# A change to a kernel

A Trainium2 kernel in raw Bass. Each change is traced through the code before it is run; then its result is given, and at the end why.

## The inputs

From the reference program:

~~~python
D_MODEL = 2048
BATCH = 1
SEQ = 256
DEPTH = 1
N_MIXERS = 4
Q_BLOCK = 128
EPS = 1e-6
FOX_HEADS = 16
FOX_HEAD_DIM = D_MODEL // FOX_HEADS
LRU_WIDTH = 2688
LRU_BLOCKS = 16
LRU_BLOCK_DIM = LRU_WIDTH // LRU_BLOCKS
CONV_WIDTH = 4
LRU_C = 8.0
SB_HEADS = 16
SB_HEAD_DIM = D_MODEL // SB_HEADS
MLSTM_HEADS = 4
MLSTM_QK_DIM = D_MODEL // 2 // MLSTM_HEADS
MLSTM_V_DIM = D_MODEL // MLSTM_HEADS
MLSTM_CHUNK = 64
MLSTM_M_INIT = -1e30
D_FF = 4 * D_MODEL
N_ATT_HEADS = 8
HEAD_DIM = 128
ATT_WIDTH = N_ATT_HEADS * HEAD_DIM
MOBA_BLOCK = 256
MOBA_TOPK = 3
Q_CHUNK = 128
N_SGU_GROUPS = 8
SGU_GROUP_DIM = 128
SGU_WIDTH = N_SGU_GROUPS * SGU_GROUP_DIM
SGU_CHUNK = 128
IN_SPLITS = (ATT_WIDTH, ATT_WIDTH, ATT_WIDTH, ATT_WIDTH,
             SGU_WIDTH, SGU_WIDTH, SGU_WIDTH,
             D_MODEL, D_MODEL)
IN_WIDTH = 4 * ATT_WIDTH + 3 * SGU_WIDTH + 2 * D_MODEL
NEG_INF = -1e30
_drawn_inputs = setup_inputs
def setup_inputs(seed=0):
    out = dict(first_inputs(seed))
    for name, value in second_inputs(seed + 1).items():
        if name != "x":
            out[name + "_2"] = value
    return out
def setup_inputs(seed=0):
    import zlib
    import numpy as np
    out = dict(_drawn_inputs(seed))
    spreads = {}
    factors = {'norm_g_2': 8.0,
     'q_norm_g_2': 25.024,
     'k_norm_g_2': 26.042,
     'sgu_norm_g_2': 27.012,
     'b_spatial_2': 4.703}
    for name, (base, spread) in spreads.items():
        noise = np.random.default_rng([zlib.crc32(name.encode()), seed]).standard_normal(out[name].shape)
        drawn = base * np.exp(spread * noise) if base else spread * noise
        out[name] = __import__('jax').numpy.asarray(drawn.astype(out[name].dtype))
    for name, factor in factors.items():
        out[name] = (out[name] * factor).astype(out[name].dtype)
    return out
~~~

## The kernel

This version passes the check below. Parts that the changes do not touch are left out, as marked.

~~~python
from contextlib import ExitStack
import concourse.bass as bass
from concourse import mybir
ALU = mybir.AluOpType
ACT = mybir.ActivationFunctionType
AX = mybir.AxisListType
F32 = mybir.dt.float32
F32R = mybir.dt.float32r
P = 128
TOK = 256
NT = TOK // P
D = 2048
KT = D // P
FOX_HEADS = 16
MOBA_HEADS = 8
FF_GROUPS = 4
CHUNK = 1024
RING = 4
TILE_CHUNKS = 2
GROUP_CHUNKS = 8
GROUP_COLS = 512
EPS = 1e-6
SCALE = float(P) ** -0.5
NEG = -1e30
GELU_CUBE = 0.044715
GELU_SCALE = 0.7978845608028654
CLOCK_STEPS = 22
TURNED_BLOCKS = [(0, 2), (2, 4), (4, 6), (6, 8), (8, 12), (12, 16)]
HALVED_CHUNKS = 2
PHASES = [("fox_v", 32), ("fox_qk", 64), ("fox_out", 32), ("mlp", 256), ("qkv", 64), ("sgu_uz", 48),
          ("gates", 64), ("proj_b", 16), ("proj_a", 16), ("out", 32)]
FIRST = {}
for _name, _n in PHASES:
    FIRST[_name] = sum(n for m, n in PHASES[:len(FIRST)])
N_CHUNKS = sum(n for _, n in PHASES)
HEAD_CHUNKS = 16
HEAD_TILES = 8
TILES_BEFORE = {"fox_qk": 0, "mlp": 32, "sgu_uz": 88, "gates": 112}
GROUPS_BEFORE = {"fox_v": 0, "fox_out": 4, "mlp_head": 8, "mlp": 10, "qkv": 26, "gates": 34, "proj_b": 42,
                 "proj_a": 46, "out": 50}
RES_ADDS = [(0, 0, 256), (0, 256, 512), (0, 512, 1024), (1, 0, 512), (1, 512, 1024), (0, 1024, 1536),
            (1, 1024, 1536), (0, 1536, 2048), (1, 1536, 2048)]
def adds_before(tokens, upto):
    return 1 + max(n for n, (t, _, end) in enumerate(RES_ADDS) if t in tokens and end <= upto)
def norm_step(s):
    return ((0,), s) if s < 4 else ((1,), s - 4) if s < 8 else ((0, 1), s - 4)
def step_count(norm, s):
    return 12 * norm - 4 + s if norm else s
def one(ap, index):
    if isinstance(index, int):
        return ap[:, index, :]
    return ap[:, bass.ds(index, 1), :].rearrange("p a n -> p (a n)")
def build(nc, stream, x, x_turned, fox_w_f, fox_b_f, norm_rows, norm_cols, w_spatial, b_spatial, head_cols, out):
    fox_scratch = nc.dram_tensor("cum_rows", (FOX_HEADS, TOK), F32, kind="Internal").ap()
    with ExitStack() as ctx:
        def sb(name, shape, dt=F32):
            return ctx.enter_context(nc.sbuf_tensor(name, shape, dt))
        def sem(name):
            return ctx.enter_context(nc.semaphore(name))
        raw = sb("raw", [P, RING, CHUNK])
        w_hi = sb("w_hi", [P, RING, CHUNK], F32R)
        w_lo = sb("w_lo", [P, RING, CHUNK], F32R)
        res = sb("res", [P, NT, D])
# ... lines 64 to 140 left out
        bank = [ctx.enter_context(nc.psum_tensor(f"bank{n}", [P, 512], F32)) for n in range(8)]
# ... lines 142 to 148 left out
        def turn_bank(s):
            return bank[(6, 7, 0, 1)[s % 4]]
        def turn_cols(norm, s, k):
            width = P * len(norm_step(s)[0])
            return turn_bank(s)[:, k * width:(k + 1) * width]
        def norm_source(norm, s, k):
            return turn_cols(norm, s, k) if norm else x_feat[:, 2 * s + k, :]
        def norm_gain(norm, kt):
            return cols[:, norm, kt:kt + 1] if norm else first_cols[:, kt:kt + 1]
        def step_tokens(norm, s):
            return slice(0, TOK) if norm == 0 or s >= 8 else slice((s // 4) * P, (s // 4 + 1) * P)
        raw_landed = [sem(f"raw_landed{n}") for n in range(RING)]
        hi_ready = sem("hi_ready")
        lo_ready = sem("lo_ready")
        chunk_done = sem("chunk_done")
        half_group_done = sem("half_group_done")
        tile_taken = [sem("tile_taken0"), sem("tile_taken1")]
        group_taken = [sem("group_taken0"), sem("group_taken1")]
        cols_in = sem("cols_in")
        hcols_in = sem("hcols_in")
        x_feat_in = [sem(f"x_feat_in{n}") for n in range(len(TURNED_BLOCKS))]
        res_in = [sem(f"res_in{n}") for n in range(4)]
        first_landed = [sem(f"first_landed{n}") for n in range(2 * HALVED_CHUNKS)]
        first_x = sem("first_x")
        first_hi = sem("first_hi")
        first_lo = sem("first_lo")
        fox_in = sem("fox_in")
        rowg_in = sem("rowg_in")
        sgu_in = sem("sgu_in")
        w_s_ready = sem("w_s_ready")
        consts_made = sem("consts_made")
        tri_made = sem("tri_made")
        scale_made = sem("scale_made")
        sumsq_ready = sem("sumsq_ready")
        mean_ready = sem("mean_ready")
        var_ready = sem("var_ready")
        rstd_ready = sem("rstd_ready")
        post_var = sem("post_var")
        post_ready = sem("post_ready")
        post_mean = sem("post_mean")
        rstd_sq_ready = sem("rstd_sq_ready")
        diag_ready = sem("diag_ready")
        rows_done = sem("rows_done")
# ... lines 192 to 290 left out
        def _(sp):
            def load(c, slot):
                sp.dma_start(raw[:, slot, :],
                             stream[bass.ds(c, 1), :, :].rearrange("a p n -> p (a n)")
                             if not isinstance(c, int) else stream[c, :, :]).then_inc(raw_landed[slot], 16)
            x_rows = x[0].rearrange("(t p) n -> p t n", p=P)
            def load_res(n):
                block_cols = slice(n * GROUP_COLS, (n + 1) * GROUP_COLS)
                sp.dma_start(res[:, :, block_cols], x_rows[:, :, block_cols]).then_inc(res_in[n], 16)
            def load_turned(n):
                k0, k1 = TURNED_BLOCKS[n]
                here = slice(4096 + k0 * TOK if n else 4080, 4096 + k1 * TOK)
                there = slice(16 + k0 * TOK if n else 0, 16 + k1 * TOK)
                sp.dma_start(gate_flat[:, here], x_turned[:, there]).then_inc(x_feat_in[n], 16)
            def load_half(c, half):
                half_cols = slice(half * GROUP_COLS, (half + 1) * GROUP_COLS)
                sp.dma_start(raw[:, c, half_cols], stream[c, :, half_cols]).then_inc(first_landed[2 * c + half], 16)
            load_turned(0)
            load_half(0, 1)
            load_turned(1)
            load_half(1, 0)
            load_half(1, 1)
            load_turned(2)
            load(2, 2)
            load_turned(3)
            load(3, 3)
            load_turned(4)
            load_turned(5)
            for j in range(1, 3):
                for slot in range(RING):
                    sp.wait_ge(lo_ready, j * RING + (slot + 1 - RING))
                    load(j * RING + slot, slot)
                    if (j, slot) in ((1, 2), (1, 3), (2, 0), (2, 1)):
                        load_res(4 * j + slot - 6)
            with sp.Fori(3, N_CHUNKS // RING) as j:
                for slot in range(RING):
                    sp.wait_ge(lo_ready, j * RING + (slot + 1 - RING))
                    load(j * RING + slot, slot)
            for n in range(4):
                for t in range(NT):
                    sp.wait_ge(out_ready, n * NT + t + 1)
                    cols_n = slice(n * GROUP_COLS, (n + 1) * GROUP_COLS)
                    sp.dma_start(out[0, t * P:(t + 1) * P, cols_n], group_sum[:, t, cols_n]).then_inc(stored, 16)
            sp.wait_ge(stored, 16 * 4 * NT)
        @block.tensor
        def _(pe):
            def feature_tile(c, slot, taken, b):
                pe.wait_ge(tile_taken[b], taken + 1)
                for half in range(TILE_CHUNKS):
                    pe.wait_ge(hi_ready, c + (half + 1))
                    for k in range(8):
                        pe.matmul(tile_sum[b][:, :], w_hi[:, slot + half, k * P:(k + 1) * P],
                                  h_both[:, 8 * half + k, :], start=half == 0 and k == 0, stop=False)
                for half in range(TILE_CHUNKS):
                    pe.wait_ge(lo_ready, c + (half + 1))
                    for k in range(8):
                        mm = pe.matmul(tile_sum[b][:, 0:TOK], w_lo[:, slot + half, k * P:(k + 1) * P],
                                       h_both[:, 8 * half + k, 0:TOK], start=False, stop=half == 1 and k == 7)
                    mm.then_inc(chunk_done, 1)
            def group_chunk(c, slot, j, dst, x_hi, x_lo, chunks=GROUP_CHUNKS, k0=0):
                pe.wait_ge(lo_ready, c + 1)
                last = j == chunks - 1
# ... lines 353 to 355 left out
                for k, t in steps:
                    w = slice(k * GROUP_COLS, (k + 1) * GROUP_COLS)
                    tt = slice(t * P, (t + 1) * P)
                    parts = ((x_hi, w_hi), (x_lo, w_hi), (x_hi, w_lo))
                    for n, (xt, wt) in enumerate(parts):
                        mm = pe.matmul(dst[t][:, :], xt[:, k0 + 2 * j + k, tt], wt[:, slot, w],
                                       start=j == 0 and k == 0 and n == 0, stop=last and k == 1 and n == 2)
                    if last and k == 1 and t == 0:
                        mm.then_inc(half_group_done, 1)
                mm.then_inc(chunk_done, 1)
            def half_chunk(c, slot, j, dst, x_hi, x_lo, t, between={}):
                pe.wait_ge(lo_ready, c + 1)
                tt = slice(t * P, (t + 1) * P)
                for k in range(2):
                    if k in between:
                        between[k]()
                    w = slice(k * GROUP_COLS, (k + 1) * GROUP_COLS)
                    parts = ((x_hi, w_hi), (x_lo, w_hi), (x_hi, w_lo))
                    for n, (xt, wt) in enumerate(parts):
                        mm = pe.matmul(dst[t][:, :], xt[:, 2 * j + k, tt], wt[:, slot, w],
                                       start=j == 0 and k == 0 and n == 0,
                                       stop=j == GROUP_CHUNKS - 1 and k == 1 and n == 2)
                if t == 1:
                    mm.then_inc(chunk_done, 1)
                elif j == GROUP_CHUNKS - 1:
                    mm.then_inc(half_group_done, 1)
            def group(c, g, taken, x_hi, x_lo, before={}, after={}):
                pe.wait_ge(group_taken[g], taken + 1)
                for j in range(GROUP_CHUNKS):
                    if j in before:
                        before[j]()
                    group_chunk(c + j, j % RING, j, group_bank[g], x_hi, x_lo)
                    if j in after:
                        after[j]()
            def group_pair(c, taken, x_hi, x_lo, before={}, after={}):
                group(c, 0, taken, x_hi, x_lo, before, after)
                group(c + GROUP_CHUNKS, 1, taken, x_hi, x_lo)
            def keep_clock(n):
                for _ in range(n):
                    pe.transpose(tile_sum[1][:, 0:P], ident[:, :], ident[:, :])
            def opening_chunk(j):
                def products(k, xt, wt, first=False):
                    w = slice(k * GROUP_COLS, (k + 1) * GROUP_COLS)
                    for t in range(NT):
                        mm = pe.matmul(group_bank[0][t][:, :], xt[:, 2 * j + k, t * P:(t + 1) * P], wt[:, j, w],
                                       start=first, stop=False)
                    return mm
                if j < HALVED_CHUNKS:
                    for k in range(2):
                        pe.wait_ge(xt_hi, 2 * j + k + 1)
                        pe.wait_ge(first_hi, 2 * j + k + 1)
                        products(k, h_hi, w_hi, j == 0 and k == 0)
                        if j == 0 and k == 0:
                            pe.wait_ge(first_x, 1)
                        else:
                            pe.wait_ge(h_ready, j + 1)
                        products(k, h_lo, w_hi)
                        pe.wait_ge(first_lo, 2 * j + k + 1)
                        mm = products(k, h_hi, w_lo)
                else:
                    pe.wait_ge(hi_ready, j + 1)
                    pe.wait_ge(h_ready, j + 1)
                    for k in range(2):
                        products(k, h_hi, w_hi)
                        products(k, h_lo, w_hi)
                    pe.wait_ge(lo_ready, j + 1)
                    for k in range(2):
                        mm = products(k, h_hi, w_lo)
                mm.then_inc(chunk_done, 1)
            def opening_groups():
                pe.wait_ge(group_taken[0], 1)
                keep_clock(CLOCK_STEPS)
                for j in range(4):
                    opening_chunk(j)
                for j in range(4, 8):
                    pe.wait_ge(h_ready, j + 1)
                    group_chunk(j, j % RING, j, group_bank[0], h_hi, h_lo)
                group(GROUP_CHUNKS, 1, 0, h_hi, h_lo)
            def turn_step(norm, s):
                tokens, j = norm_step(s)
                pe.wait_ge(res_added, len(RES_ADDS) * (norm - 1) + adds_before(tokens, 512 * (j // 2 + 1) if s else 256))
                if s >= 4:
                    pe.wait_ge(h_ready, step_count(norm, s - 4) + 1)
                for k in range(2):
                    for n, t in enumerate(tokens):
                        f0 = j * 256 + k * P
                        mm = pe.transpose(turn_cols(norm, s, k)[:, n * P:(n + 1) * P], res[:, t, f0:f0 + P],
                                          ident[:, :])
                mm.then_inc(xt_done, 1)
            def last_group(c, taken, norm, x_hi, x_lo, before={}):
# ... lines 446 to 454 left out
                for j in range(4, 8):
                    half_chunk(c + j, j - 4, j, group_bank[1], x_hi, x_lo, 1,
                               {1: lambda: turn_step(norm, 0)} if j == 7 else {})
                turn_step(norm, 1)
            def first_groups(c, taken, norm):
                def h_in(s):
                    pe.wait_ge(h_ready, step_count(norm, s) + 1)
# ... lines 462 to 477 left out
            def scores(n):
                pe.wait_ge(q_ready, n + 1)
                pe.wait_ge(k_ready, n + 1)
                pe.matmul(score[:, 0:P], q_head[:, 0:P], k_head[:, 0:P], start=True, stop=True)
                pe.matmul(score[:, P:384], q_head[:, P:TOK], k_head[:, :], start=True,
                          stop=True).then_inc(s_done, 1)
            def turn_probs(n):
                pe.wait_ge(prob_ready, 2 * n + 2)
                for b in range(3):
                    mm = pe.transpose(turned[:, b * P:(b + 1) * P], prob[:, b * P:(b + 1) * P], ident[:, :])
                mm.then_inc(t_done, 1)
            def weigh_values(n):
                pe.wait_ge(probT_ready, n + 1)
                pe.wait_ge(v_head_ready, n + 1)
                if not isinstance(n, int) or n >= 1:
                    pe.wait_ge(att_ready, n)
                pe.matmul(pv_sum[:, 0:TOK], v_head[:, 0, :], probT[:, 0:TOK], start=True, stop=False)
                pe.matmul(pv_sum[:, P:TOK], v_head[:, 1, :], probT[:, TOK:384], start=False,
                          stop=True).then_inc(pv_done, 1)
# ... lines 497 to 502 left out
            def rows_of_rstd(norm):
                pe.wait_ge(diag_ready, norm)
                for t in range(NT):
                    mm = pe.matmul(score[:, t * P:(t + 1) * P], ones[:, :], rstd_diag[:, t, :],
                                   start=True, stop=True)
                mm.then_inc(rows_done, 1)
            def turn_gates():
                pe.wait_ge(f_rows_ready, 2)
                for t in range(NT):
                    mm = pe.matmul(turned[:, 256 + 16 * t:272 + 16 * t], f_rows[:, t * P:(t + 1) * P], f_fold,
                                   start=True, stop=True)
                mm.then_inc(f_turned, 1)
# ... lines 515 to 524 left out
            def fox_head(h, heads_before):
                c = FIRST["fox_qk"] + h * 4
                feature_tile(c, 0, h, 0)
                if heads_before >= 2:
                    turn_probs(h - 2)
                if heads_before >= 1:
                    scores(h - 1)
                feature_tile(c + 2, 2, h, 1)
                if heads_before >= 2:
                    weigh_values(h - 2)
# ... lines 535 to 538 left out
            def heads_in(j):
                return lambda: pe.wait_ge(att_ready, 2 * j + 2)
            def tail(*steps):
                def run():
                    for step, n in steps:
                        step(n)
                return run
# ... lines 546 to 550 left out
            def turn_head(g):
                pe.wait_ge(head_squared, 2 * g + 2)
                if g == 1:
                    pe.wait_ge(head_ready, 4)
                for b in range(2):
                    for q in range(2):
                        for t in range(NT):
                            f0 = g * GROUP_COLS + (2 * b + q) * P
                            mm = pe.transpose(bank[6 + b][:, q * TOK + t * P:q * TOK + (t + 1) * P],
                                              head_h[:, t, f0:f0 + P], ident[:, :])
                    mm.then_inc(head_turned, 1)
            def mlp_tiles(g, i):
                c = FIRST["mlp"] + g * 64
                for b in range(2):
                    feature_tile(c + (i * 4 + 2 * b), 2 * b, g * 8 + (i + 12), b)
                    if isinstance(i, int) and b == 0:
                        turn_head(i - 4)
            def hidden_in(g, j):
                if isinstance(g, int) and g == 0:
                    return lambda: (pe.wait_ge(head_ready, 2 * j + 2) if j < 4 else pe.wait_ge(ff_ready, 2 * j - 6))
                return lambda: pe.wait_ge(ff_ready, g * 16 + (2 * j - 6))
            def hidden_of(g):
                return {j: hidden_in(g, j) for j in range(8)}
# ... lines 574 to 639 left out
            def turn_merged(n):
                pe.wait_ge(merged_f, 2 * n + 2)
                if n >= 1:
                    pe.wait_ge(merged_ready, 4 * n)
                for b in range(2):
                    for q in range(2):
                        for t in range(NT):
                            f0 = (2 * b + q) * P
                            mm = pe.transpose(bank[6 + b][:, q * TOK + t * P:q * TOK + (t + 1) * P],
                                              merged[n % 2][:, t, f0:f0 + P], ident[:, :])
                    mm.then_inc(merged_turned, 1)
            def project(name, n, taken, k0, after={}):
                pe.wait_ge(gate_taken[n % 2], taken)
                for j in range(4):
                    group_chunk(FIRST[name] + 4 * n + j, j, j, gate_bank[n % 2], a_hi, a_lo, 4, k0)
                    if j in after:
                        after[j]()
            pe.wait_ge(sgu_ready, 8)
            for n in range(4):
                project("proj_b", n, 5 + n // 2, 8,
                        {1: lambda: weigh_values(FOX_HEADS + MOBA_HEADS - 1)} if n == 0 else {})
            pe.wait_ge(att_ready, FOX_HEADS + MOBA_HEADS)
            for n in range(4):
                project("proj_a", n, 7 + n // 2, 0, {2: lambda m=n - 1: turn_merged(m)} if n else {})
            def merged_in(j):
                return lambda: pe.wait_ge(merged_ready, 2 * j + 2)
            pe.wait_ge(gate_taken[0], 9)
            group_pair(FIRST["out"], 17, h_hi, h_lo, before={j: merged_in(j) for j in range(8)},
                       after={2: lambda: turn_merged(3)})
            group_pair(FIRST["out"] + 16, 18, h_hi, h_lo)
        @block.scalar
        def _(act):
            def split(c, slot, lap):
                act.wait_ge(chunk_done, c + 1)
                act.wait_ge(raw_landed[slot], lap * 16 + 16)
                nc.scalar.activation(w_hi[:, slot, :], raw[:, slot, :], ACT.Copy).then_inc(hi_ready, 1)
            def splits(c, lap, slots):
                for s in slots:
                    split(c + s, s, lap)
            def norm_block(norm, s):
                if norm:
                    act.wait_ge(xt_done, 12 * (norm - 1) + s + 1)
                else:
                    act.wait_ge(x_feat_in[min(s, s // 2 + 2)], 16)
                for k in range(2):
                    norm_half(norm, s, k)
            def norm_half(norm, s, k):
                kt = 2 * (norm_step(s)[1] if norm else s) + k
                nc.scalar.activation(h_hi[:, kt, step_tokens(norm, s)], norm_source(norm, s, k), ACT.Copy,
                                     scale=norm_gain(norm, kt)).then_inc(xt_hi, 1)
            def exps(n):
                act.wait_ge(max_ready, n * 2 + 2)
                nc.scalar.activation(prob[:, 0:P], logit[:, 0:P], ACT.Exp, bias=neg_max[:, 0:1],
                                     accum_out=row_sum[:, 0:1]).then_inc(exp_ready, 1)
                nc.scalar.activation(prob[:, P:384], logit[:, P:384], ACT.Exp, bias=neg_max[:, 1:2],
                                     accum_out=row_sum[:, 1:2]).then_inc(exp_ready, 1)
            def keep_probT(n):
                act.wait_ge(t_done, n + 1)
                nc.scalar.activation(probT[:, :], turned[:, 0:384], ACT.Copy).then_inc(probT_ready, 1)
            def fox_att_hi(n):
                act.wait_ge(pv_done, n + 1)
                nc.scalar.activation(one(a_hi, n), pv_sum[:, 0:TOK], ACT.Copy).then_inc(att_hi, 1)
            act.dma_start(raw[:, 0, 0:GROUP_COLS], stream[0, :, 0:GROUP_COLS]).then_inc(first_landed[0], 16)
            act.wait_ge(consts_made, 1)
            nc.scalar.activation(sq_all[:, 0:1], half_neg[:, 0:1], ACT.Copy)
            act.dma_start(cols[:, :, :], norm_cols).then_inc(cols_in, 16)
            act.dma_start(hcols[:, :], head_cols).then_inc(hcols_in, 16)
            def res_square(norm, n):
                b, t = n // 2, n % 2
                if norm > 0:
                    act.wait_ge(res_added, len(RES_ADDS) * (norm - 1) + adds_before((t,), 512 * (b + 1)))
                else:
                    act.wait_ge(res_in[b], 16)
                if n > 0:
                    act.wait_ge(sumsq_ready, 8 * norm + n)
                nc.scalar.activation(junk, res[:, t, b * GROUP_COLS:(b + 1) * GROUP_COLS], ACT.Square,
                                     accum_out=sq_sum[:, t, b:b + 1]).then_inc(sumsq_ready, 1)
            def first_split(s):
                act.wait_ge(raw_landed[s], 16)
                nc.scalar.activation(w_hi[:, s, :], raw[:, s, :], ACT.Copy).then_inc(hi_ready, 1)
            def first_half(c, half):
                half_cols = slice(half * GROUP_COLS, (half + 1) * GROUP_COLS)
                act.wait_ge(first_landed[2 * c + half], 16)
                nc.scalar.activation(w_hi[:, c, half_cols], raw[:, c, half_cols], ACT.Copy).then_inc(first_hi, 1)
            def halves_split(c):
                act.sem_inc(raw_landed[c], 16)
                act.wait_ge(first_hi, 2 * c + 2)
                act.sem_inc(hi_ready, 1)
            c = FIRST["fox_v"]
            act.wait_ge(x_feat_in[0], 16)
            norm_half(0, 0, 0)
            first_half(0, 0)
            norm_half(0, 0, 1)
            first_half(0, 1)
            halves_split(0)
            norm_block(0, 1)
            for half in range(2):
                first_half(1, half)
            halves_split(1)
            norm_block(0, 2)
            first_split(2)
            norm_block(0, 3)
            first_split(3)
            act.dma_start(w_f, fox_w_f).then_inc(fox_in, 16)
            for t in range(NT):
                act.dma_start(b_f[:, t, :], fox_b_f.broadcast_to([P, FOX_HEADS])).then_inc(fox_in, 16)
            for j in range(17):
                if j + 4 < 8:
                    norm_block(0, j + 4)
                split(c + j, j % RING, 1 + j // RING)
# ... lines 750 to 781 left out
            def group_squares(c, g, n, sums, done):
                act.wait_ge(half_group_done, GROUPS_BEFORE["fox_out"] + n + 1)
                for t in range(NT):
                    if t == 1:
                        act.wait_ge(chunk_done, c + GROUP_CHUNKS)
                    if t == 1:
                        act.wait_ge(done, 2 * n + 1)
                    elif n >= 1:
                        act.wait_ge(done, 2 * n)
                    nc.scalar.activation(junk, group_bank[g][t][:, :], ACT.Square,
                                         accum_out=sums[:, t, n:n + 1]).then_inc(done, 1)
            def next_split(k):
                split(k, k % RING, k // RING + 1)
            c = FIRST["fox_out"]
            for n in range(4):
                for j in range(8 if n < 3 else 4):
                    k = 8 * n + j
                    if j == 7:
                        group_squares(c + 8 * n, n % 2, n, sq_sum, group_sq)
                    next_split(c + k)
                    if n == 0 and j == 1:
                        keep_probT(14)
                    if n == 0 and j == 2:
                        exps(15)
                    if n == 0 and j == 3:
                        fox_att_hi(14)
                    if n == 0 and j == 4:
                        keep_probT(15)
                    if n == 0 and j == 5:
                        fox_att_hi(15)
            def boundary(norm, e, square):
# ... lines 813 to 824 left out
            def fox_square(t):
                if t == 0:
                    act.wait_ge(half_group_done, GROUPS_BEFORE["fox_out"] + 4)
                else:
                    act.wait_ge(chunk_done, FIRST["fox_out"] + 32)
                act.wait_ge(group_sq, 6 + t)
                nc.scalar.activation(junk, group_bank[1][t][:, :], ACT.Square,
                                     accum_out=sq_sum[:, t, 3:4]).then_inc(group_sq, 1)
# ... lines 833 to 838 left out
            def keep_head(g):
                for t in range(NT):
                    nc.scalar.activation(head_h[:, t, g * GROUP_COLS:(g + 1) * GROUP_COLS], group_bank[g][t][:, :],
                                         ACT.Relu).then_inc(head_relu, 1)
                act.wait_ge(head_relu, 2 * g + 2)
                act.sem_inc(group_taken[g], 1)
                for t in range(NT):
                    half = head_h[:, t, g * GROUP_COLS:(g + 1) * GROUP_COLS]
                    nc.scalar.activation(half, half, ACT.Square).then_inc(head_squared, 1)
            def head_to_hi(g):
                for b in range(2):
                    act.wait_ge(head_turned, 2 * g + b + 1)
                    for q in range(2):
                        nc.scalar.activation(a_hi[:, 4 * g + 2 * b + q, :], bank[6 + b][:, q * TOK:(q + 1) * TOK],
                                             ACT.Copy).then_inc(head_hi, 1)
# ... lines 854 to 861 left out
            def mlp_tiles(g, i):
                c = FIRST["mlp"] + g * 64
                lap = g * 16 + (FIRST["mlp"] // RING + 1)
                for b in range(2):
                    tile = g * 16 + (i * 2 + (b - HEAD_TILES))
                    c_b = c + (i * 4 + 2 * b)
                    split(c_b, 2 * b, lap + i)
                    act.wait_ge(relu2_ready, tile + 1)
                    nc.scalar.activation(one(a_hi, i * 2 + b), relu2[b], ACT.Copy).then_inc(ff_hi, 1)
                    split(c_b + 1, 2 * b + 1, lap + i)
                    if isinstance(i, int) and b == 0:
                        head_to_hi(i - 4)
            def mlp_group(g, start, last):
# ... lines 875 to 890 left out
            def ff_square(n, t):
                act.wait_ge(ff_sum_ready, 24 + 2 * n + t + 1)
                if 2 * n + t > 0:
                    act.wait_ge(ff_sq, 2 * n + t)
                nc.scalar.activation(junk, group_sum[:, t, n * GROUP_COLS:(n + 1) * GROUP_COLS],
                                     ACT.Square, accum_out=sq_sum[:, t, n:n + 1]).then_inc(ff_sq, 1)
            mlp_tiles(0, 4)
# ... lines 898 to 911 left out
            for n in range(2):
                act.wait_ge(rstd_ready, 3)
                for t in range(NT):
                    m = 2 * n + t
                    cols_n = slice(n * GROUP_COLS, (n + 1) * GROUP_COLS)
                    nc.scalar.activation(vb[:, t, cols_n], group_bank[n][t][:, :], ACT.Copy,
                                         scale=rstd[:, t:t + 1]).then_inc(vb_x, 1)
# ... lines 919 to 933 left out
                for t in range(NT):
                    m = 2 * n + t
                    act.wait_ge(vb_gelu, m + 1)
                    nc.scalar.activation(gelu_a[:, t, :], vb[:, t, n * GROUP_COLS:(n + 1) * GROUP_COLS],
                                         ACT.Square).then_inc(vb_sq2, 1)
                if n == 0:
# ... lines 940 to 952 left out
            def uz_chunks(base, i, b):
                return (FIRST["sgu_uz"] + base * 16 + (i * 4 + 2 * b),
                        i + (FIRST["sgu_uz"] // RING + base * 4 + 1))
# ... lines 956 to 984 left out
            def moba_att_hi(n):
                act.wait_ge(att_f_ready, n - 15)
                nc.scalar.activation(one(a_hi, n - FOX_HEADS), att_f[:, :], ACT.Copy).then_inc(att_hi, 1)
            def gate_head(h, b, first):
# ... lines 989 to 1002 left out
                for t in range(NT):
                    nc.scalar.activation(gate[:, t, bass.ds(h * GROUP_COLS, GROUP_COLS)], gate_bank[b][t][:, :],
                                         ACT.Tanh, scale=half_rstd[:, t:t + 1]).then_inc(gate_ready, 1)
                act.wait_ge(gate_ready, h * 2 + 2)
# ... lines 1007 to 1015 left out
            def merged_to_hi(n):
                for b in range(2):
                    act.wait_ge(merged_turned, 2 * n + b + 1)
                    for q in range(2):
                        nc.scalar.activation(h_hi[:, 4 * n + 2 * b + q, :], bank[6 + b][:, q * TOK:(q + 1) * TOK],
                                             ACT.Copy, scale=0.5).then_inc(merged_hi, 1)
# ... lines 1022 to 1027 left out
            for k in range(16):
                next_split(c + k)
                if k >= 4 and k % 4 == 2:
                    merged_to_hi(k // 4 - 1)
            c = FIRST["out"]
# ... lines 1033 to 1037 left out
        def _(dve):
            def rest(c, slot):
                dve.wait_ge(hi_ready, c + (RING + 1))
                nc.vector.tensor_tensor(w_lo[:, slot, :], raw[:, slot, :], w_hi[:, slot, :].bitcast(F32),
                                        ALU.subtract).then_inc(lo_ready, 1)
            def rests(c, slots):
                for s in slots:
                    rest(c + s, s)
            def norm_block(norm, s):
                dve.wait_ge(xt_hi, 2 * step_count(norm, s) + 2)
                for k in range(2):
                    ins = norm_half(norm, s, k)
                ins.then_inc(h_ready, 1)
            def norm_half(norm, s, k):
                kt = 2 * (norm_step(s)[1] if norm else s) + k
                tt = step_tokens(norm, s)
                return nc.vector.scalar_tensor_tensor(
                    out=h_lo[:, kt, tt], in0=norm_source(norm, s, k), scalar=norm_gain(norm, kt),
                    in1=h_hi[:, kt, tt].bitcast(F32), op0=ALU.mult, op1=ALU.subtract)
            def soften(n, add):
                dve.wait_ge(s_done, n + 1)
                nc.vector.tensor_tensor(logit[:, :], score[:, 0:384], add[:, :], ALU.add).then_inc(logit_ready, 1)
                dve.wait_ge(logit_ready, n + 1)
                nc.vector.tensor_reduce(neg_max[:, 0:1], logit[:, 0:P], AX.X, ALU.max,
                                        negate=True).then_inc(max_ready, 1)
                nc.vector.tensor_reduce(neg_max[:, 1:2], logit[:, P:384], AX.X, ALU.max,
                                        negate=True).then_inc(max_ready, 1)
            def normalise(n):
                dve.wait_ge(exp_ready, n * 2 + 2)
                nc.vector.reciprocal(row_inv[:, :], row_sum[:, :]).then_inc(inv_ready, 1)
                dve.wait_ge(inv_ready, n + 1)
                nc.vector.tensor_scalar(prob[:, 0:P], prob[:, 0:P], row_inv[:, 0:1], None,
                                        ALU.mult).then_inc(prob_ready, 1)
                nc.vector.tensor_scalar(prob[:, P:384], prob[:, P:384], row_inv[:, 1:2], None,
                                        ALU.mult).then_inc(prob_ready, 1)
            def fox_att_lo(n):
                dve.wait_ge(att_hi, n + 1)
                nc.vector.tensor_tensor(one(a_lo, n), pv_sum[:, 0:TOK], one(a_hi, n).bitcast(F32),
                                        ALU.subtract).then_inc(att_ready, 1)
            def add_halves(dst, bank_rows):
                return nc.vector.tensor_reduce(dst, bank_rows[:, :].rearrange("p (s t) -> p t s", s=2), AX.X,
                                               ALU.add)
            for s in (*tile_taken, *group_taken, *gate_taken):
                dve.sem_inc(s, 1)
            def first_rest(s):
                dve.wait_ge(hi_ready, s + 1)
                nc.vector.tensor_tensor(w_lo[:, s, :], raw[:, s, :], w_hi[:, s, :].bitcast(F32),
                                        ALU.subtract).then_inc(lo_ready, 1)
            def scale_of_rows(norm):
                dve.wait_ge(sumsq_ready, 8 * norm + 8)
                nc.vector.tensor_reduce(sq_all[:, :], sq_sum[:, :, :], AX.X, ALU.add).then_inc(mean_ready, 1)
            def diagonal(norm):
                dve.wait_ge(rstd_ready, norm)
                for t in range(NT):
                    ins = nc.vector.tensor_scalar(rstd_diag[:, t, :], ident[:, :], rstd[:, t:t + 1], None, ALU.mult)
                ins.then_inc(diag_ready, 1 if norm == 1 else 2)
            def keep_rows(n):
                dve.wait_ge(rows_done, n)
                nc.vector.tensor_copy(rstd_rows[:, :], score[:, 0:TOK]).then_inc(rows_ready, 1)
            def keep_v(n):
                g = n % 2
                dve.wait_ge(chunk_done, FIRST["fox_v"] + 8 * (n + 1))
                cols_n = slice(n * GROUP_COLS, (n + 1) * GROUP_COLS)
                for t in range(NT):
                    nc.vector.tensor_scalar(fox_v[:, t, cols_n], group_bank[g][t][:, :], rstd[:, t:t + 1], None,
                                            ALU.mult).then_inc(v_ready, 1)
                dve.wait_ge(v_ready, 2 * n + 2)
                dve.sem_inc(group_taken[g], 1)
            def first_half(c, half):
                half_cols = slice(half * GROUP_COLS, (half + 1) * GROUP_COLS)
                dve.wait_ge(first_hi, 2 * c + half + 1)
                nc.vector.tensor_tensor(w_lo[:, c, half_cols], raw[:, c, half_cols],
                                        w_hi[:, c, half_cols].bitcast(F32), ALU.subtract).then_inc(first_lo, 1)
            def halves_split(c):
                dve.wait_ge(first_lo, 2 * c + 2)
                dve.sem_inc(lo_ready, 1)
            c = FIRST["fox_v"]
            dve.wait_ge(xt_hi, 1)
            norm_half(0, 0, 0).then_inc(first_x, 1)
            first_half(0, 0)
            dve.wait_ge(xt_hi, 2)
            norm_half(0, 0, 1).then_inc(h_ready, 1)
            first_half(0, 1)
            halves_split(0)
            norm_block(0, 1)
            for half in range(2):
                first_half(1, half)
            halves_split(1)
            norm_block(0, 2)
            first_rest(2)
            norm_block(0, 3)
            first_rest(3)
            for j in range(12):
                if j + 4 < 8:
                    norm_block(0, j + 4)
                rest(c + j, j % RING)
# ... lines 1134 to 1156 left out
            nc.vector.scalar_tensor_tensor(out=f_abs, in0=f_z, scalar=-1.0, in1=f_z, op0=ALU.mult,
                                           op1=ALU.min).then_inc(f_step, 1)
            nc.vector.tensor_scalar(f_min, f_z, 0.0, None, ALU.min).then_inc(f_step, 1)
            dve.wait_ge(f_exp_ready, 2)
            dve.wait_ge(f_step, 2)
# ... lines 1162 to 1203 left out
            def total_squares(t):
                nc.vector.tensor_reduce(sq_all[:, t:t + 1], sq_sum[:, t, :], AX.X, ALU.add).then_inc(post_mean, 1)
            def next_rest(k):
                rest(k, k % RING)
            def add_res(norm, n):
                t, start, end = RES_ADDS[n]
                cols_n = slice(start, end)
                if n == 0 or n == 3:
                    dve.wait_ge(post_ready, 2 * norm + t - 1)
                if n == 7:
                    dve.wait_ge(group_gained, 8 * norm)
                nc.vector.scalar_tensor_tensor(out=res[:, t, cols_n], in0=group_sum[:, t, cols_n],
                                               scalar=post_rstd[:, t:t + 1], in1=res[:, t, cols_n],
                                               op0=ALU.mult, op1=ALU.add).then_inc(res_added, 1)
# ... lines 1218 to 1247 left out
            def fox_gain(n, t):
                cols_n = slice(n * GROUP_COLS, (n + 1) * GROUP_COLS)
                dve.wait_ge(group_sq, 2 * n + t + 1)
                nc.vector.tensor_tensor(group_sum[:, t, cols_n], group_bank[n % 2][t][:, :],
                                        rowg[:, cols_n], ALU.mult).then_inc(group_gained, 1)
                if t == 1:
                    dve.wait_ge(group_gained, 2 * n + 2)
                    dve.sem_inc(group_taken[n % 2], 1)
            c = FIRST["fox_out"]
            for n in range(4):
                for j in range(8 if n < 3 else 4):
                    if j == 7:
                        dve.wait_ge(rowg_in, 16)
                        for t in range(NT):
                            fox_gain(n, t)
                    next_rest(c + 8 * n + j)
                    if n == 0 and j == 1:
                        dve.wait_ge(bias_ready, 16)
                        soften(15, bias)
                    if n == 0 and j == 2:
                        normalise(15)
                    if n == 0 and j == 3:
                        fox_att_lo(14)
                    if n == 0 and j == 5:
                        fox_att_lo(15)
            def fox_total(t):
                dve.wait_ge(group_sq, 7 + t)
                total_squares(t)
# ... lines 1276 to 1279 left out
            def mlp_tiles(g, i):
                c = FIRST["mlp"] + g * 64
                for b in range(2):
# ... lines 1283 to 1295 left out
                    rest(c_b + 1, 2 * b + 1)
                    if isinstance(i, int) and b == 0:
                        head_to_lo(i - 4)
            def head_to_lo(g):
                for b in range(2):
                    dve.wait_ge(head_hi, 4 * g + 2 * b + 2)
                    for q in range(2):
                        kt = 4 * g + 2 * b + q
                        nc.vector.tensor_tensor(a_lo[:, kt, :], bank[6 + b][:, q * TOK:(q + 1) * TOK],
                                                a_hi[:, kt, :].bitcast(F32), ALU.subtract).then_inc(head_ready, 1)
# ... lines 1306 to 1332 left out
            def add_half(g, n, b, t):
                c = FIRST["mlp"] + g * 64
                if t == 0:
                    dve.wait_ge(half_group_done, g * 4 + (n + (GROUPS_BEFORE["mlp"] + 1)))
                else:
                    dve.wait_ge(chunk_done, c + (n * 8 + 40))
                dst = group_sum[:, t, bass.ds(n * GROUP_COLS, GROUP_COLS)]
                nc.vector.scalar_tensor_tensor(out=dst, in0=group_bank[b][t][:, :],
                                               scalar=rstd_sq[:, t:t + 1], in1=dst, op0=ALU.mult,
                                               op1=ALU.add).then_inc(ff_sum_ready, 1)
            def add_group(g, n, b):
                for t in range(NT):
                    add_half(g, n, b, t)
                dve.wait_ge(ff_sum_ready, g * 8 + (n * 2 + 2))
                dve.sem_inc(group_taken[b], 1)
            def ff_gain(n, t):
                cols_n = slice(n * GROUP_COLS, (n + 1) * GROUP_COLS)
                dve.wait_ge(ff_sq, 2 * n + t + 1)
                nc.vector.tensor_tensor(group_sum[:, t, cols_n], group_sum[:, t, cols_n],
                                        rowg[:, cols_n], ALU.mult).then_inc(group_gained, 1)
            def ff_drain(t):
                add_half(FF_GROUPS - 1, 3, 1, t)
                if t == 1:
                    dve.wait_ge(ff_sum_ready, 8 * FF_GROUPS)
                    dve.sem_inc(group_taken[1], 1)
            def ff_total(t):
                dve.wait_ge(ff_sq, 7 + t)
                total_squares(t)
# ... lines 1361 to 1424 left out
            def scale_tile(b, c, g):
                dve.wait_ge(chunk_done, c + 2)
                add_halves(uz_x[b], tile_sum[b]).then_inc(uz_summed, 1)
                dve.wait_ge(uz_summed, g + 1)
                dve.sem_inc(tile_taken[b], 1)
                nc.vector.tensor_tensor(uz_x[b], uz_x[b], rstd_rows[:, :], ALU.mult).then_inc(uz_scaled, 1)
                dve.wait_ge(uz_scaled, g + 1)
# ... lines 1432 to 1482 left out
            def moba_gated(n):
                dve.wait_ge(pv_done, n + 1)
                nc.vector.scalar_tensor_tensor(out=att_f[:, :], in0=pv_sum[:, 0:TOK], scalar=0.5,
                                               in1=one(za_silu, n - FOX_HEADS), op0=ALU.mult,
                                               op1=ALU.mult).then_inc(att_f_ready, 1)
            def moba_att_lo(n):
                dve.wait_ge(att_hi, n + 1)
                dve.wait_ge(att_f_ready, n - 15)
                nc.vector.tensor_tensor(one(a_lo, n - FOX_HEADS), att_f[:, :],
                                        one(a_hi, n - FOX_HEADS).bitcast(F32),
                                        ALU.subtract).then_inc(att_ready, 1)
# ... lines 1494 to 1532 left out
            def merged_to_lo(n):
                for b in range(2):
                    dve.wait_ge(merged_hi, 4 * n + 2 * b + 2)
                    for q in range(2):
                        kt = 4 * n + 2 * b + q
                        nc.vector.scalar_tensor_tensor(out=h_lo[:, kt, :], in0=bank[6 + b][:, q * TOK:(q + 1) * TOK],
                                                       scalar=0.5, in1=h_hi[:, kt, :].bitcast(F32), op0=ALU.mult,
                                                       op1=ALU.subtract).then_inc(merged_ready, 1)
# ... lines 1541 to 1584 left out
            def pow_norm(dst, n, var, ready):
                nc.gpsimd.tensor_scalar(mean_sq[:, :], sq_all[:, :], 1.0 / D, EPS, ALU.mult,
                                        ALU.add).then_inc(var, 1)
                pool.wait_ge(var, n)
                nc.gpsimd.tensor_tensor(dst[:, :], mean_sq[:, :], half_neg[:, 0:2], ALU.pow).then_inc(ready, 1)
# ... lines 1590 to 1633 left out
            def pow_post(n):
                t = n % 2
                pool.wait_ge(post_mean, n + 1)
                nc.gpsimd.tensor_scalar(mean_sq[:, t:t + 1], sq_all[:, t:t + 1], 1.0 / D, EPS, ALU.mult,
                                        ALU.add).then_inc(post_var, 1)
                pool.wait_ge(post_var, n + 1)
                nc.gpsimd.tensor_tensor(post_rstd[:, t:t + 1], mean_sq[:, t:t + 1], half_neg[:, t:t + 1],
                                        ALU.pow).then_inc(post_ready, 1)
# ... lines 1642 to 1665 left out
            def rows_by_head(dst, src, r, h):
                for t in range(NT):
                    s = src[:, t, bass.ds(h * P, P)]
                    c = r[:, t, bass.ds(h, 1)].broadcast_to([P, P])
                    ins = nc.gpsimd.tensor_tensor(dst[:, t, :], s, c, ALU.mult)
                return ins
# ... lines 1672 to 1686 left out
            def stage_moba(h, first):
                if not first:
                    pool.wait_ge(qk_turned, h)
                rows_by_head(qk_norm[:, 0:2, :], qkv, head_rstd, h).then_inc(qk_norm_ready, 1)
                rows_by_head(qk_norm[:, 2:4, :], qkv, head_rstd, h + 8).then_inc(qk_norm_ready, 1)
                if first:
                    pool.wait_ge(mixed_ready, 16)
                else:
                    pool.wait_ge(pv_done, h + FOX_HEADS)
                nc.gpsimd.tensor_copy(v_head[:, :, :],
                                      qkv[:, :, bass.ds(h * P + 2048, P)]).then_inc(v_head_ready, 1)
# ... lines 1698 to 1700 left out
def feature_tiles(w):
    k, f = w.shape
    return w.reshape(k // 1024, 8, P, f // P, P).transpose(3, 0, 2, 1, 4).reshape(-1, P, CHUNK)
def token_groups(w):
    k, f = w.shape
    return w.reshape(k // 256, 2, P, f // GROUP_COLS, GROUP_COLS).transpose(3, 0, 2, 1, 4).reshape(-1, P, CHUNK)
def paired_groups(w):
    groups = token_groups(w).reshape(2, 2, GROUP_CHUNKS // 2, P, CHUNK)
    return groups.transpose(1, 0, 2, 3, 4).reshape(-1, P, CHUNK)
def kernel(**inputs):
# ... lines 1711 to 1750 left out
    aps = [nc.dram_tensor(f"in_{name}", v.shape, mybir.dt.from_np(v.dtype), kind="ExternalInput").ap()
           for name, v in arrays.items()]
    out = nc.dram_tensor("out", (1, TOK, D), F32, kind="ExternalOutput").ap()
# ... lines 1754 to 1757 left out
~~~

## The check

Each version is built for the chip and then run in the instruction-level simulator with its race detector on. The run must end, and the outputs must be finite and agree with the reference within bounds. A version can fail by a data race, a semaphore race, a deadlock, NaN or inf, wrong values, a read of memory that it has not written, or a refusal by the build. The simulator fills memory that was never written with NaN and refuses most reads of bytes that still belong to an earlier tile.

## Change 1, to the kernel above

~~~diff
--- before.py
+++ after.py
@@ -25,7 +25,7 @@
 GELU_CUBE = 0.044715
 GELU_SCALE = 0.7978845608028654
 CLOCK_STEPS = 22
-TURNED_BLOCKS = [(0, 2), (2, 4), (4, 6), (6, 8), (8, 12), (12, 16)]
+TURNED_BLOCKS = [(0, 1), (1, 2), (2, 4), (4, 6), (6, 8), (8, 10), (10, 12), (12, 16)]
 HALVED_CHUNKS = 2
 PHASES = [("fox_v", 32), ("fox_qk", 64), ("fox_out", 32), ("mlp", 256), ("qkv", 64), ("sgu_uz", 48),
           ("gates", 64), ("proj_b", 16), ("proj_a", 16), ("out", 32)]
@@ -170,6 +170,7 @@
         res_in = [sem(f"res_in{n}") for n in range(4)]
         first_landed = [sem(f"first_landed{n}") for n in range(2 * HALVED_CHUNKS)]
         first_x = sem("first_x")
+        opening_hi = sem("opening_hi")
         first_hi = sem("first_hi")
         first_lo = sem("first_lo")
         fox_in = sem("fox_in")
@@ -306,20 +307,22 @@
                 half_cols = slice(half * GROUP_COLS, (half + 1) * GROUP_COLS)
                 sp.dma_start(raw[:, c, half_cols], stream[c, :, half_cols]).then_inc(first_landed[2 * c + half], 16)
             load_turned(0)
+            load_turned(1)
             load_half(0, 1)
-            load_turned(1)
+            load_turned(2)
             load_half(1, 0)
             load_half(1, 1)
-            load_turned(2)
+            load_turned(3)
             load(2, 2)
-            load_turned(3)
+            load_turned(4)
             load(3, 3)
-            load_turned(4)
             load_turned(5)
             for j in range(1, 3):
                 for slot in range(RING):
                     sp.wait_ge(lo_ready, j * RING + (slot + 1 - RING))
                     load(j * RING + slot, slot)
+                    if (j, slot) in ((1, 0), (1, 1)):
+                        load_turned(6 + slot)
                     if (j, slot) in ((1, 2), (1, 3), (2, 0), (2, 1)):
                         load_res(4 * j + slot - 6)
             with sp.Fori(3, N_CHUNKS // RING) as j:
@@ -403,7 +406,10 @@
                 if j < HALVED_CHUNKS:
                     for k in range(2):
                         pe.wait_ge(xt_hi, 2 * j + k + 1)
-                        pe.wait_ge(first_hi, 2 * j + k + 1)
+                        if j == 0 and k == 0:
+                            pe.wait_ge(opening_hi, 1)
+                        else:
+                            pe.wait_ge(first_hi, 2 * j + k)
                         products(k, h_hi, w_hi, j == 0 and k == 0)
                         if j == 0 and k == 0:
                             pe.wait_ge(first_x, 1)
@@ -680,7 +686,7 @@
                 if norm:
                     act.wait_ge(xt_done, 12 * (norm - 1) + s + 1)
                 else:
-                    act.wait_ge(x_feat_in[min(s, s // 2 + 2)], 16)
+                    act.wait_ge(x_feat_in[min(s + 1, 7)], 16)
                 for k in range(2):
                     norm_half(norm, s, k)
             def norm_half(norm, s, k):
@@ -723,12 +729,14 @@
                 nc.scalar.activation(w_hi[:, c, half_cols], raw[:, c, half_cols], ACT.Copy).then_inc(first_hi, 1)
             def halves_split(c):
                 act.sem_inc(raw_landed[c], 16)
-                act.wait_ge(first_hi, 2 * c + 2)
+                if c == 0:
+                    act.wait_ge(opening_hi, 1)
+                act.wait_ge(first_hi, 2 * c + 1)
                 act.sem_inc(hi_ready, 1)
             c = FIRST["fox_v"]
             act.wait_ge(x_feat_in[0], 16)
             norm_half(0, 0, 0)
-            first_half(0, 0)
+            act.wait_ge(x_feat_in[1], 16)
             norm_half(0, 0, 1)
             first_half(0, 1)
             halves_split(0)
@@ -1105,13 +1113,18 @@
                 dve.sem_inc(group_taken[g], 1)
             def first_half(c, half):
                 half_cols = slice(half * GROUP_COLS, (half + 1) * GROUP_COLS)
-                dve.wait_ge(first_hi, 2 * c + half + 1)
+                if c == 0 and half == 0:
+                    dve.wait_ge(opening_hi, 1)
+                else:
+                    dve.wait_ge(first_hi, 2 * c + half)
                 nc.vector.tensor_tensor(w_lo[:, c, half_cols], raw[:, c, half_cols],
                                         w_hi[:, c, half_cols].bitcast(F32), ALU.subtract).then_inc(first_lo, 1)
             def halves_split(c):
                 dve.wait_ge(first_lo, 2 * c + 2)
                 dve.sem_inc(lo_ready, 1)
             c = FIRST["fox_v"]
+            dve.wait_ge(first_landed[0], 16)
+            nc.vector.tensor_copy(w_hi[:, 0, 0:GROUP_COLS], raw[:, 0, 0:GROUP_COLS]).then_inc(opening_hi, 1)
             dve.wait_ge(xt_hi, 1)
             norm_half(0, 0, 0).then_inc(first_x, 1)
             first_half(0, 0)
~~~

### Trace

1. The diff in order.
- `TURNED_BLOCKS` grows from six blocks to eight. It sets the length of `x_feat_in` and the column slices in `load_turned`.
- A new semaphore, `opening_hi`.
- SP: the first `load_turned` calls are reordered. Blocks 6 and 7 move into the `j == 1` trips of the load loop.
- PE `opening_chunk`: the first wait is on `opening_hi`, and the others use `first_hi >= 2 * j + k`.
- ACT `norm_block`: the index becomes `min(s + 1, 7)`.
- ACT `halves_split`: new thresholds. The opening drops `first_half(0, 0)` and gains a wait on `x_feat_in[1]`.
- DVE `first_half`: new waits. A `tensor_copy` into `w_hi[:, 0, 0:GROUP_COLS]` is put first.

2. Do the eight blocks cover what six did? Block 0 has k0=0, k1=1: `here` is 4080..4352 and `there` is 0..272. Both are 272 columns, the sixteen leading ones included. Block 1 is 4352..4608 from 272..528. Block 2 is 4608..5120. Block 5 (8,10) is 6144..6656, block 6 is 6656..7168 and block 7 (12,16) is 7168..8192. These are contiguous, disjoint and end where the old list ended. Source and destination widths match throughout, so coverage is complete.

3. Does each reader wait for the right block? `norm_source` for norm 0 reads `x_feat[:, 2 * s + k, :]`.
- s=0, k=0 reads tile 0 after `x_feat_in[0]`; k=1 reads tile 1 after the added `act.wait_ge(x_feat_in[1], 16)`.
- s=1 waits on index 2, block (2,4), tiles 2 and 3. s=2 uses index 3 and s=3 index 4, tiles 6 and 7.
- s=4 uses index 5, block (8,10), tiles 8 and 9. s=5 uses index 6, tiles 10 and 11.
- s=6 uses index 7, block (12,16), tiles 12 and 13. s=7 is clamped to 7, tiles 14 and 15.

DVE reads the same tiles after `xt_hi >= 2 * s + 2` (1 and 2 for s=0), which ACT raises after its own waits. The definition of `first_cols` is in left-out lines. The sixteen columns before 4096 that ride on block 0 still arrive with block 0, and ACT waits on that first. Each semaphore gets one DMA of 16 and a wait for the full 16, which is the count the Trainium skill's DMA page requires for landed data.

4. Can the deferred blocks 6 and 7 block the opening? SP at j=1, slot 0 waits `lo_ready >= 4 + (0 + 1 - 4)` = 1, then issues `load(4, 0)` and `load_turned(6)`. Slot 1 waits for 2 and issues `load(5, 1)` and `load_turned(7)`. The needs for them are ACT's `norm_block(0, 5)` at loop j=1 and `norm_block(0, 6)` at j=2.

`lo_ready` 1 and 2 come from DVE's two `halves_split` calls. These need `first_lo` 2 and 4, `first_hi` up to 3, and norm blocks 0 and 1, so only turned blocks 0 to 2, all issued without a wait. ACT reaches `first_half(1, 1)` before any need of block 6. In DVE, `norm_block(0, 5)` comes after `first_rest(3)`. No cycle closes.

Between them ACT's `split(4, ...)` at j=0 waits for `chunk_done >= 1` and chunk 4. PE's chunk 0 needs only `xt_hi` 2, `h_ready`, `first_lo` 2 and the hi semaphores, while chunk 4 is issued just before block 6. No wait there depends on blocks 6 or 7.

5. Does every `first_hi` threshold match its increment? ACT now increments it for (0,1), (1,0) and (1,1): values 1, 2, 3, all from one engine.
- PE: j=0,k=1 waits 1; j=1,k=0 waits 2; j=1,k=1 waits 3.
- DVE: (0,1) waits 1; (1,0) waits 2; (1,1) waits 3.
- ACT: `halves_split(0)` waits 1 plus `opening_hi`; `halves_split(1)` waits 3.

The old 2c+2 becomes 2c+1 because one increment went away. No printed wait asks for 4. `first_lo` still gets four DVE increments, so its 2 and 4 hold.

6. Are the bytes of the moved half written and ordered? The half is `raw[:, 0, 0:512]`, loaded by ACT's first DMA with `first_landed[0]`. DVE now waits `first_landed[0] >= 16` before the copy, so the removed ACT wait is replaced by the reading engine's own. The copy raises `opening_hi`. PE waits for it before its first `products(0, h_hi, w_hi, ...)`, and DVE's `first_half(0, 0)` waits for it before reading `w_hi` back. That wait matters, since the vector page says program order alone does not make a same-engine read-after-write safe; it is present.

7. What reuses those bytes next? `load(4, 0)` overwrites raw slot 0 after `lo_ready >= 1`. That follows `first_lo >= 2`, hence both DVE subtracts, the copy through `opening_hi`, and ACT's half-1 read through `first_hi` 1. `split(4, 0)` rewrites `w_hi` slot 0 after `chunk_done >= 1`. PE raises it behind `first_lo` 2, so the DVE reads of `w_hi` are finished, and behind its own matmuls. The slot is free on both sides.

8. Does the DVE copy start a cycle? It needs only ACT's DMA, issued before `act.wait_ge(consts_made, 1)`. DVE's preceding instructions are `sem_inc` calls. ACT's wait on `opening_hi` in `halves_split(0)` therefore depends on nothing ACT has still to do. DVE's next wait, `xt_hi >= 1`, comes from ACT's first `norm_half`, placed ahead of that wait.

9. Is `raw_landed[0]` still coherent? ACT adds 16 by `sem_inc` and `load(4, 0)` adds 16. ACT's `split` at lap 1 waits for 32, both increments, after its own `sem_inc`. The threshold cannot be met by one alone.

10. Is the copy legal, and does it give the same value? Both operands are SBUF, 512 elements, start partition 0, fp32 in and float32r out. DVE already writes float32r in `w_lo` and `h_lo`. Could the high part differ from ACT's Copy? `w_lo` is formed as `raw` minus the stored `w_hi` bits, so any rounding difference is carried into the low product. The Trainium skill does not say how a float32r output rounds on each engine; the printed subtraction uses whatever was stored.

11. Could the later DMA of blocks 6 and 7 hit another user of `gate_flat`? Earlier these loads were issued with no wait at all. The printed gate writers, `gate_head` tanh outputs, come far later and past the consumers of these blocks. Aliases in left-out lines cannot be checked. Three more semaphores are a small growth.

12. Weighing: counts, blocks, slot reuse and wait order all close. The riskiest new access is the DVE write of `w_hi[:, 0, 0:GROUP_COLS]`, closed for PE by `pe.wait_ge(opening_hi, 1)` and for DVE by the matching wait in `first_half`. The residue is float32r rounding on DVE and the left-out lines. The forecast is that the version should pass.

Verdict before the run: it passes the check (chance of passing: 90 in 100).

### Result

The version passed the check.

## Why change 1 passed

A near version failed with a semaphore race:

~~~text
SemaphoreRace: Activation (I-5506) increments semaphore 131:first_hi from 1 to 2 and is not ordered after DVE (I-7404)'s wait for it >= 1, which can be met by DVE (I-7400) (incremented it to 1) and also by this update: on hardware the wait may pass after either.
~~~

From that version to this one:

~~~diff
--- before.py
+++ after.py
@@ -171,4 +171,5 @@
         first_landed = [sem(f"first_landed{n}") for n in range(2 * HALVED_CHUNKS)]
         first_x = sem("first_x")
+        opening_hi = sem("opening_hi")
         first_hi = sem("first_hi")
         first_lo = sem("first_lo")
@@ -406,5 +407,8 @@
                     for k in range(2):
                         pe.wait_ge(xt_hi, 2 * j + k + 1)
-                        pe.wait_ge(first_hi, 2 * j + k + 1)
+                        if j == 0 and k == 0:
+                            pe.wait_ge(opening_hi, 1)
+                        else:
+                            pe.wait_ge(first_hi, 2 * j + k)
                         products(k, h_hi, w_hi, j == 0 and k == 0)
                         if j == 0 and k == 0:
@@ -726,5 +730,7 @@
             def halves_split(c):
                 act.sem_inc(raw_landed[c], 16)
-                act.wait_ge(first_hi, 2 * c + 2)
+                if c == 0:
+                    act.wait_ge(opening_hi, 1)
+                act.wait_ge(first_hi, 2 * c + 1)
                 act.sem_inc(hi_ready, 1)
             c = FIRST["fox_v"]
@@ -1108,5 +1114,8 @@
             def first_half(c, half):
                 half_cols = slice(half * GROUP_COLS, (half + 1) * GROUP_COLS)
-                dve.wait_ge(first_hi, 2 * c + half + 1)
+                if c == 0 and half == 0:
+                    dve.wait_ge(opening_hi, 1)
+                else:
+                    dve.wait_ge(first_hi, 2 * c + half)
                 nc.vector.tensor_tensor(w_lo[:, c, half_cols], raw[:, c, half_cols],
                                         w_hi[:, c, half_cols].bitcast(F32), ALU.subtract).then_inc(first_lo, 1)
@@ -1116,5 +1125,5 @@
             c = FIRST["fox_v"]
             dve.wait_ge(first_landed[0], 16)
-            nc.vector.tensor_copy(w_hi[:, 0, 0:GROUP_COLS], raw[:, 0, 0:GROUP_COLS]).then_inc(first_hi, 1)
+            nc.vector.tensor_copy(w_hi[:, 0, 0:GROUP_COLS], raw[:, 0, 0:GROUP_COLS]).then_inc(opening_hi, 1)
             dve.wait_ge(xt_hi, 1)
             norm_half(0, 0, 0).then_inc(first_x, 1)
~~~

The weak point is moving the first high half, `w_hi[:, 0, 0:GROUP_COLS]`, from ACT to DVE while ACT goes on producing the other halves. Two engines then signal progress, and a count shared between them does not say which half is ready unless their increments are ordered. The change gives the DVE copy its own semaphore, `.then_inc(opening_hi, 1)`, so `first_hi` has ACT alone as incrementer and its values 1, 2, 3 follow ACT's order.

The near version had the copy end in `.then_inc(first_hi, 1)`. Its message names DVE (I-7400) as raising `first_hi` to 1, DVE (I-7404) waiting for 1, and Activation (I-5506) raising it from 1 to 2 without being ordered after that wait. I-7404 is likely the wait in DVE's `first_half(0, 0)`, and I-5506 likely ACT's `first_half(0, 1)`. Up to there ACT waits only for `consts_made`, turned blocks 0 and 1 and `first_landed[1]`, none of which follows the copy, so its increment could have come first and met a wait meant for the copy. The deciding rule, from the message, is that a wait must not be satisfiable by an increment ordered neither after it nor after the increments it counts. Here `dve.wait_ge(opening_hi, 1)` and `pe.wait_ge(opening_hi, 1)` can be met only by the copy.

The trace in hindsight. The forecast was right. Steps 5 and 6 decided it: step 5 notes the remaining `first_hi` increments are "all from one engine", with 1, 2, 3 matching every printed wait, and step 6 ties the copy to `opening_hi` for both PE and DVE. The trace did not say that a shared count would race, though it recorded the fact that prevents it.

Step 4 is right that ACT reaches `first_half(1, 1)` before any need of block 6. Two details are wrong and change nothing: steps 4 and 7 write `split(4, ...)` for the call at j=0, which is `split(0, 0, 1)` and converts chunk 4, and step 4's list of what PE's chunk 0 "needs only" leaves out `first_x`, `group_taken[0]` and `consts_made`, none of which depends on blocks 6 or 7.

The result settles, for the simulator, the doubts over float32r rounding in step 10 and aliases of `gate_flat` in step 11. Rounding on a chip: not run.

To carry over. When one of several pieces counted on a semaphore moves to another engine, check whether a wait meant for that piece can be met by an increment of the other engine that is ordered neither after that wait nor after the increments it counts, and, where its increment leaves that semaphore, that all thresholds that counted the removed increment drop by it.
